# A change to a kernel

A Trainium2 kernel in raw Bass. Each change is traced through the code before it is run; then its result is given, and at the end why.

## The inputs

From the reference program:

~~~python
D_MODEL = 1024
BATCH = 1
SEQ = 512
DEPTH = 1
D_RNN = D_MODEL
RNN_HEADS = 8
RNN_BLOCK = D_RNN // RNN_HEADS
RNN_CONV = 4
RG_C = 8.0
ATT_HEADS = 8
HEAD_DIM = 128
ATT_WIDTH = ATT_HEADS * HEAD_DIM
Q_BLOCK = 128
D_FF = 3 * D_MODEL
FFN_CONV = 3
EPS = 1e-6
IN_SPLITS = (D_RNN, D_RNN, ATT_WIDTH, ATT_WIDTH, ATT_WIDTH, D_MODEL, D_MODEL)
D_IN = sum(IN_SPLITS)
CHUNK = 64
LEFT_CHUNKS = 8
BAND = LEFT_CHUNKS + 1
EPS_2 = 1e-5
D_FF_2 = 2816
SSD_HEADS = 16
SSD_HEAD_DIM = 64
SSD_INNER = SSD_HEADS * SSD_HEAD_DIM
SSD_GROUPS = 2
SSD_STATE = 128
CONV_WIDTH = 4
CONV_DIM = SSD_INNER + 2 * SSD_GROUPS * SSD_STATE
ATT_HEAD_DIM = 64
ATT_INNER = ATT_HEADS * ATT_HEAD_DIM
MAX_REL = 256
MIX_WIDTH = SSD_INNER + ATT_INNER
PROJ_DIM = SSD_INNER + CONV_DIM + SSD_HEADS + 3 * ATT_INNER
_drawn_inputs = setup_inputs
def setup_inputs(seed=0):
    out = dict(first_inputs(seed))
    for name, value in second_inputs(seed + 1).items():
        if name != "x":
            out[name + "_2"] = value
    return out
def setup_inputs(seed=0):
    import zlib
    import numpy as np
    out = dict(_drawn_inputs(seed))
    spreads = {}
    factors = {'conv_b': 4.909,
     'rg_ba': 37.598,
     'rg_bx': 8.0,
     'q_norm_g': 8.0,
     'k_norm_g': 8.0,
     'ffn_conv_b': 8.0,
     'ffn1_norm_2': 7.065,
     'mix_norm_2': 11.895,
     'conv_b_2': 29.282,
     'ssd_norm_2': 121.722,
     'rel_bias_2': 36.23,
     'ffn2_norm_2': 30.112,
     'final_norm_2': 22.394,
     'd_skip_2': 64.0}
    for name, (base, spread) in spreads.items():
        noise = np.random.default_rng([zlib.crc32(name.encode()), seed]).standard_normal(out[name].shape)
        drawn = base * np.exp(spread * noise) if base else spread * noise
        out[name] = __import__('jax').numpy.asarray(drawn.astype(out[name].dtype))
    for name, factor in factors.items():
        out[name] = (out[name] * factor).astype(out[name].dtype)
    return out
~~~

## The kernel

This version passes the check below. Parts that the changes do not touch are left out, as marked.

~~~python
import numpy as np
import concourse.bass as bass
from concourse import mybir
from contextlib import ExitStack
F32 = mybir.dt.float32
F32R = mybir.dt.float32r
BF16 = mybir.dt.bfloat16
ACT = mybir.ActivationFunctionType
ALU = mybir.AluOpType
AX = mybir.AxisListType
P = 128
S = 512
D = 1024
KD = D // P
HEADS = 8
NJ1 = 3 * D // P
NJ2 = 2816 // P
NT = S // P
RING = 4
BLOCKS = 8
UNIT = BLOCKS * P
ARENA_COLS = 26 * S + 264
EPS1 = 1e-6
EPS2 = 1e-5
NEG = -1e30
SEG_OFF = [0, 512, 1024, 896]
SEG_BANK = [(0, 0), (1, 0), (2, 0), (1, 384)]
SEG_W = [S - P * i for i in range(NT)]
# ... lines 29 to 35 stand in the diff
U_DN1 = U_UP1 + 2 * NJ1
U_UPA = U_DN1 + 24
U_DNA = U_UPA + 2 * NJ2
U_BC = U_DNA + 24
U_PAIR = U_BC + 5
PAIR_UNITS = 8
U_OUT2 = U_PAIR + 4 * PAIR_UNITS
# ... lines 43 to 48 stand in the diff
                       (U_PAIR, U_OUT2, 28), (U_OUT2, U_UPB, 12), (U_UPB, U_DNB, 2 * NJ2)):
    SPLIT_BEFORE[_to] = SPLIT_BEFORE[_from] + _n
Q, K, ADA0, V, ADA1, XR, ADA2, YR, ADA3, GA, GATES, GB = range(HEAD_UNITS)
HEAD_SPLIT = {Q: (0, 0), K: (1, 1), V: (2, 0), XR: (3, 1), YR: (4, 0), GA: (5, 1), GB: (6, 0),
              HEAD_UNITS + Q: (7, 0), HEAD_UNITS + K: (8, 1)}
HEAD_ADA = (ADA0, ADA1, ADA2, ADA3)
BIAS = 7
def split_at(base, loc):
    if base == U_HEAD:
        n, slot = HEAD_SPLIT[loc]
        return SPLIT_BEFORE[base] + n, slot
# ... lines 60 to 62 left out
def per_iteration(base, stride):
    return 7 if base in (U_HEAD, U_PAIR) else stride
# ... lines 65 to 69 left out
             ("ffn_conv_w", 3 * 48), ("ffn_conv_b", 48), ("ffn1_norm_2", 8), ("mix_norm_2", 8),
             ("conv_w_2", 48), ("conv_b_2", 12), ("d_skip_2", 8), ("ssd_norm_2", 8),
             ("ffn2_norm_2", 8), ("final_norm_2", 8), ("dt_bias_2", 1), ("a_log_2", 1)]
VEC = {}
_at = 0
for _name, _n in VEC_SIZES:
# ... lines 76 to 82 stand in the diff
            return ctx.enter_context(nc.sbuf_tensor(name, shape, dt))
        def sem(name):
            return ctx.enter_context(nc.semaphore(name))
        XT = sb("XT", [P, KD * S])
        HH = sb("HH", [P, KD * S], F32R)
        HL = sb("HL", [P, KD * S], F32R)
# ... lines 89 to 91 left out
        with ExitStack() as mixers:
            ARENA = mixers.enter_context(nc.sbuf_tensor("ARENA", [P, ARENA_COLS], F32))
            MIX = mixers.enter_context(nc.sbuf_tensor("MIX", [P, KD * S], F32))
# ... lines 95 to 98 left out
        ring = sb("ring", [P, RING, UNIT])
        WH = sb("WH", [P, 2, UNIT], F32R)
        WL = sb("WL", [P, 2, UNIT], F32R)
        vec = sb("vec", [P, N_VEC])
# ... lines 103 to 111 left out
        ADA = sb("ADA", [P, 4 * P])
# ... lines 113 to 116 left out
        ones = sb("ones", [P, P])
# ... lines 118 to 125 left out
        SS = sb("SS", [P, S])
        SQ = sb("SQ", [P, S])
        RT = sb("RT", [P, S])
        RS = sb("RS", [P, S])
# ... lines 130 to 181 left out
            d["YY"] = t(S)
            return d
        bank = [ctx.enter_context(nc.psum_tensor(f"bank{b}", [P, S], F32)) for b in range(8)]
        def v(name, k=0, n=1):
            return vec[:, VEC[name] + k:VEC[name] + k + n]
        def vd(name, k):
# ... lines 188 to 193 stand in the diff
        arrived = [sem(f"arrived{s}") for s in range(RING)]
        w_high = sem("w_high")
        w_low = sem("w_low")
        h_high = sem("h_high")
        h_low = sem("h_low")
# ... lines 199 to 205 stand in the diff
        vec_in_s = sem("vec_in_s")
        x_in_s = sem("x_in_s")
        out_s = sem("out_s")
        consts = sem("consts")
        pool_step = sem("pool_step")
        prep_a = sem("prep_a")
        prep_v = sem("prep_v")
        signs = sem("signs")
        mod_done = sem("mod_done")
        res_done = sem("res_done")
        sq_done = sem("sq_done")
        ss_done = sem("ss_done")
        ss_clear = sem("ss_clear")
        ms_done = sem("ms_done")
        rt_done = sem("rt_done")
        rc_done = sem("rc_done")
        dg_done = sem("dg_done")
        rs_done = sem("rs_done")
        h_mul = sem("h_mul")
        h_add = sem("h_add")
        up_act = sem("up_act")
        ff_done = sem("ff_done")
# ... lines 228 to 232 left out
        q = {n: sem("m1_" + n) for n in names}
        cgv_act = sem("cgv_act")
        cg_dve = sem("cg_dve")
        cv_dve = sem("cv_dve")
# ... lines 237 to 240 left out
                 "yms yrt yrc ydg yrs ynorm").split()
        r = {n: sem("m2_" + n) for n in names}
        block = ctx.enter_context(nc.Block())
        @block.sync
        def _(sp):
# ... lines 246 to 252 stand in the diff
                sp.dma_start(ring[:, u % RING, :], src).then_inc(arrived[u % RING], 16)
            def after_split(base, loc, i=0, stride=0):
                sp.wait_ge(w_low, i * per_iteration(base, stride) + (split_at(base, loc)[0] + 1))
                next_unit(base, loc, i, stride)
            def all_split(base, units, body=4):
# ... lines 258 to 274 stand in the diff
                        next_unit(U_HEAD, loc, h, HEAD_UNITS)
                    else:
                        after_split(U_HEAD, loc, h, HEAD_UNITS)
            all_split(U_OUT1, U_BC - U_OUT1)
            for j in range(5):
                after_split(U_BC, j)
            with sp.Fori(0, 4) as t:
                for loc in range(PAIR_UNITS):
                    if loc == BIAS:
                        sp.wait_ge(r["s_add"], t * 8 + 8)
                        next_unit(U_PAIR, loc, t, PAIR_UNITS)
                    else:
                        after_split(U_PAIR, loc, t, PAIR_UNITS)
            all_split(U_OUT2, N_UNITS - RING - U_OUT2)
            for k in range(0, KD, 2):
                sp.wait_ge(h_mul, 8 * (N_RES - 1) + k + 2)
                sp.dma_start(out[:, k * S:(k + 2) * S], XT[:, k * S:(k + 2) * S]).then_inc(out_s, 16)
            sp.wait_ge(out_s, 16 * KD // 2)
        @block.gpsimd
        def _(pool):
# ... lines 295 to 302 left out
            for t, value in ((ones, 1.0), (negones, -1.0), (negtri, -1.0), (ident, 0.0),
                             (identb, 0.0), (strictb, NEG), (chunkb, NEG)):
                step(nc.gpsimd.memset(t[:, :], value))
            keep(negtri[:, :], ALU.is_ge, 0.0, [[-1, P]], 1)
            keep(strictb[:, :], ALU.is_ge, 0.0, [[-1, P]], 1)
            keep(ident[:, :], ALU.not_equal, 1.0, [[-1, P]], 1)
            keep(identb[:, :], ALU.not_equal, 1.0, [[-1, P]], 1)
# ... lines 310 to 315 stand in the diff
                pool.wait_ge(w_high, i * per + (n + 1))
                nc.gpsimd.tensor_tensor(WL[:, slot, :], ring[:, u % RING, :], WH[:, slot, :].bitcast(F32),
                                        ALU.subtract).then_inc(w_low, 1)
            def split_units(first, end):
                start = U_OUT1 if first < U_PAIR else U_OUT2
                loops = (end - first) // 4
                if loops > 1:
                    with pool.Fori(0, loops) as i:
# ... lines 324 to 329 left out
            def lows(before):
                for k in range(POOL_TILES):
                    pool.wait_ge(h_high, before + k + 1)
                    nc.gpsimd.tensor_tensor(tile_of(HL, k), tile_of(MIX, k), tile_of(HH, k).bitcast(F32),
# ... lines 334 to 370 left out
        def _(pe):
            mm = nc.tensor.matmul
            def unit_wait(base, loc, i=0, stride=0):
                u = base + loc
                pe.wait_ge(arrived[u % RING], 16 * (u // RING + 1) + i * (16 * (stride // RING)))
            def blk(base, loc, b, n=1):
                return ring[:, (base + loc) % RING, b * P:(b + n) * P]
            def part(W, base, loc, b):
                return W[:, split_at(base, loc)[1], b * P:(b + 1) * P]
            def split_wait(base, loc, i=0, per=0):
                pe.wait_ge(w_low, i * per + (split_at(base, loc)[0] + 1))
# ... lines 382 to 386 left out
            def product(out_ap, base, loc, xh, xl, n, start=True, stop=True, ready=None):
                for k in range(n):
                    if ready is not None:
                        pe.wait_ge(h_high, ready + k + 1)
                    mm(out_ap, part(WL, base, loc, k), xh(k), start=(start and k == 0), stop=False)
                    mm(out_ap, part(WH, base, loc, k), xh(k), start=False, stop=False)
                for k in range(n):
                    if ready is not None:
                        low_wait(ready, k)
                    last = mm(out_ap, part(WH, base, loc, k), xl(k), start=False, stop=(stop and k == n - 1))
                return last
            def project(out_ap, base, loc, i=0, stride=0, ready=None):
                split_wait(base, loc, i, per_iteration(base, stride))
                product(out_ap, base, loc, lambda k: tile_of(HH, k), lambda k: tile_of(HL, k), KD,
                        ready=ready).then_inc(unit_done, 1)
            def token_sums(b):
                for t in range(NT):
                    last = mm(bank[b][:, t:t + 1], SS[:, t * P:(t + 1) * P], ones[:, 0:1], start=True, stop=True)
                return last
            def spread(b):
                return mm(bank[b][:, :], ones[:, :], RT[:, :], start=True, stop=True)
# ... lines 408 to 439 stand in the diff
            def head_rest(h):
                def proj(b, loc):
# ... lines 442 to 458 stand in the diff
                last.then_inc(q["v_tr"], 1)
                proj(5, YR)
                pe.wait_ge(q["qn_done"], h + 1)
                pe.wait_ge(q["kn_done"], h + 1)
                pe.wait_ge(q["v_evac"], 2 * h + 2)
                for i in (0, 1, 3, 2):
                    mm(seg_bank((2, 3, 4), i), M["KN"][:, i * P:(i + 1) * P], M["QN"][:, i * P:S],
                       start=(i != 3), stop=False, skip_group_check=True)
                    b, c = SEG_BANK[i]
# ... lines 468 to 474 stand in the diff
                pe.wait_ge(q["conv_done"], 4 * h + 4)
                pe.wait_ge(q["rk_done"], h + 1)
                mm(bank[1][:, :], blk(U_HEAD, GATES, 0), M["XC"], start=True, stop=True).then_inc(q["r_mm"], 1)
                pe.wait_ge(q["gy_done"], h + 1)
                mm(bank[5][:, :], blk(U_HEAD, GATES, 1), M["XC"], start=True, stop=True).then_inc(unit_done, 1)
# ... lines 480 to 483 left out
                for part_of_p in ("PH", "PL"):
                    if part_of_p == "PL":
                        pe.wait_ge(q["pl_done"], h + 1)
                    for i in range(NT):
                        for j in range(i, NT):
                            last = mm(seg_bank((2, 3, 4), i, (j - i) * P), (negtri_r if i == j else negones_r)[:, :],
                                      M[part_of_p][:, SEG_OFF[j]:SEG_OFF[j] + SEG_W[j]], start=False,
                                      stop=(part_of_p == "PL" and i == NT - 1), skip_group_check=True)
                last.then_inc(q["s_done"], 1)
            def head_out(h):
                pe.wait_ge(q["att_done"], 3 * h + 3)
                pe.wait_ge(q["sga_done"], h + 1)
                for i in range(NT):
                    last = mm(bank[7][:, i * P:S], M["VT"][:, i * P:(i + 1) * P],
                              M["AT"][:, SEG_OFF[i]:SEG_OFF[i] + SEG_W[i]], start=(i == 0), stop=(i == NT - 1))
                last.then_inc(q["pv_done"], 1)
# ... lines 500 to 511 left out
            def ffn(u_up, u_dn, nj, before, n_res, conv, ready):
# ... lines 513 to 524 left out
                with pe.Fori(0, 2) as i:
                    for m in range(4):
                        pe.wait_ge(res_done, i * 4 + (8 * n_res + m - 3))
                        for n in range(3):
# ... lines 529 to 531 left out
                            product(bank[4 + m][:, :], u_dn, 3 * m + n,
                                    lambda k: tile_of(FH, n * BLOCKS + k), lambda k: tile_of(FL, n * BLOCKS + k),
                                    min(BLOCKS, nj - n * BLOCKS), n == 0, n == 2).then_inc(unit_done, 1)
# ... lines 535 to 539 left out
            N = mixer2_tiles()
# ... lines 541 to 544 left out
            def g_product(g):
                for i in (0, 1, 3, 2):
                    last = mm(seg_bank((0, 1, 2), i), N["BT"][:, g * S + i * P:g * S + (i + 1) * P],
                              N["CT"][:, g * S + i * P:(g + 1) * S], start=(i != 3), stop=True, skip_group_check=True)
                last.then_inc(r["g_mm"], 1)
# ... lines 550 to 556 left out
            for t in range(NT):
                last = mm(bank[5][:, 64 + t * 16:64 + (t + 1) * 16], N["CS"][:, t * P:(t + 1) * P], ident[:, 0:16],
                          start=True, stop=True)
            last.then_inc(r["tr_dt"], 1)
# ... lines 561 to 565 left out
            def pair(t, is_last):
                def proj(b, loc):
                    project(bank[b][:, :], U_PAIR, loc, t, PAIR_UNITS)
                def source_rows(a, b):
                    pe.wait_ge(r["xs_silu"], 2 * t + a + 1)
                    for i in range(NT):
                        last = nc.tensor.transpose(bank[b][:, i * P:(i + 1) * P], N["XS"][a][:, i * P:(i + 1) * P], ident[:, :])
# ... lines 573 to 578 left out
                def head_y(a, hh, b):
                    pe.wait_ge(r["mm_done"], 4 * t + 2 * a + hh + 1)
                    for i in range(NT):
                        last = mm(bank[b][hh * 64:(hh + 1) * 64, i * P:S], N["XD"][a][:, i * P + hh * 64:i * P + (hh + 1) * 64],
                                  N[f"ED{hh}"][:, SEG_OFF[i]:SEG_OFF[i] + SEG_W[i]], start=(i == 0), stop=(i == NT - 1))
                    last.then_inc(r["y_mm"], 1)
                def scores(hh):
                    for i in (3, 2, 0, 1):
# ... lines 587 to 593 left out
                        last = mm(bank[b][:, c + w - P:c + w], identb[:, :], chunkb[:, :], start=False, stop=True,
                                  skip_group_check=True)
                    last.then_inc(r["s_mm"], 1)
                def turn(hh):
                    pe.wait_ge(r["s_nrm"], 8 * t + 4 * hh + 4)
                    for j in range(NT):
                        for i in range(j, NT):
# ... lines 601 to 603 left out
                            last = nc.tensor.transpose(bank[b][:, c + (i - j) * P:c + (i - j + 1) * P],
                                                       N["SC"][:, at:at + P], ident[:, :])
                    last.then_inc(r["t_mm"], 1)
                def values(hh):
                    pe.wait_ge(r["t_evac"], 6 * t + 3 * hh + 6)
                    for j in range(NT):
                        last = mm(bank[7][hh * 64:(hh + 1) * 64, j * P:S], N["V2"][:, j * P + hh * 64:j * P + (hh + 1) * 64],
                                  N["PT"][:, SEG_OFF[j]:SEG_OFF[j] + SEG_W[j]], start=(j == 0), stop=(j == NT - 1))
                    last.then_inc(r["pv_mm"], 1)
# ... lines 613 to 629 left out
                for i in range(NT):
                    last = nc.tensor.transpose(bank[1][:, i * P:(i + 1) * P], N["VF"][:, i * P:(i + 1) * P], ident[:, :])
                last.then_inc(r["v_tr"], 1)
# ... lines 633 to 644 left out
                if is_last:
                    pe.wait_ge(r["yss_done"], 8)
                    token_sums(4).then_inc(r["yms"], 1)
                    turn(1)
                    pe.wait_ge(r["ydg"], 1)
                    spread(4).then_inc(r["yrs"], 1)
# ... lines 651 to 660 left out
            for m in range(KD):
# ... lines 662 to 665 left out
                for k in range(12):
# ... lines 667 to 673 left out
                    xh, xl = (tile_of(MH, k), tile_of(ML, k)) if k < 4 else (tile_of(HH, k - 4), tile_of(HL, k - 4))
                    wh, wl = (part(W, U_OUT2, b // BLOCKS, b % BLOCKS) for W in (WH, WL))
                    mm(bank[m % 4][:, :], wl, xh, start=(k == 0), stop=False)
                    mm(bank[m % 4][:, :], wh, xh, start=False, stop=False)
                    last = mm(bank[m % 4][:, :], wh, xl, start=False, stop=(k == 11))
                    if b % BLOCKS == BLOCKS - 1:
                        last.then_inc(unit_done, 1)
                    elif k == 11:
                        last.then_inc(r["yms"], 1)
            sum_squares(4)
            ffn(U_UPB, U_DNB, NJ2, NJ1 + NJ2, 5, False, 48)
            sum_squares(5)
        @block.scalar
        def _(act):
            A = nc.scalar.activation
# ... lines 689 to 696 stand in the diff
                A(WH[:, split_at(base, loc)[1], :], ring[:, u % RING, :], ACT.Copy).then_inc(w_high, 1)
            def weights_only(base, units, body=4):
                with act.Fori(0, units // body) as i:
                    for j in range(body):
                        act.wait_ge(unit_done, i * body + (base + j + 1))
                        weight_high(base, j + 2, i, body)
            def high(n, col=None):
                for k in range(KD):
                    act.wait_ge(h_mul, 8 * n + k + 1)
                    if col is None:
                        A(tile_of(HH, k), tile_of(MIX, k), ACT.Copy).then_inc(h_high, 1)
                    else:
                        A(tile_of(HH, k), tile_of(MIX, k), ACT.Identity, bias=MOD[:, col + k:col + k + 1]).then_inc(h_high, 1)
            def high_of_mix(done, before):
                for k in range(KD):
                    act.wait_ge(done, before + k + 1)
                    A(tile_of(HH, k), tile_of(MIX, k), ACT.Copy).then_inc(h_high, 1)
# ... lines 714 to 720 left out
            A(lam_t[:, 8:16], lam_t[:, 0:8], ACT.Exp, scale=-1.0).then_inc(prep_a, 1)
            act.wait_ge(prep_a, 2)
            A(lam_t[:, 16:24], lam_t[:, 8:16], ACT.Ln, bias=one[:, :]).then_inc(prep_a, 1)
# ... lines 724 to 727 left out
            act.wait_ge(x_in_s, 16)
            for k in range(KD):
                A(tile_of(MIX, k), tile_of(XT, k), ACT.Square).then_inc(sq0_done, 1)
# ... lines 731 to 735 left out
            M = mixer1_tiles()
            with act.Fori(0, HEADS) as h:
                def finished(loc):
                    act.wait_ge(unit_done, h * HEAD_UNITS + (U_HEAD + loc + 1))
# ... lines 740 to 751 left out
                A(M["RQ"], bank[0][:, :], ACT.Sqrt, bias=eps1[:, :], scale=1.0 / P).then_inc(q["rq_done"], 1)
                act.wait_ge(q["k_ms"], h + 1)
                A(M["RK"], bank[1][:, :], ACT.Sqrt, bias=eps1[:, :], scale=1.0 / P).then_inc(q["rk_done"], 1)
                finished(XR)
                A(M["XR"][:, 3:3 + S], bank[7][:, :], ACT.Copy).then_inc(q["xr_evac"], 1)
# ... lines 757 to 766 left out
                A(M["EZ"], M["AZ"], ACT.Exp, scale=-1.0).then_inc(q["ez_done"], 1)
                act.wait_ge(q["ez_done"], h + 1)
                A(M["LP"], M["EZ"], ACT.Ln, bias=one[:, :]).then_inc(q["lnp_done"], 1)
# ... lines 770 to 772 left out
                A(M["RG"], bank[1][:, :], ACT.Sigmoid, bias=vd("rg_ba", h)).then_inc(q["rg_sig"], 1)
                finished(GATES)
                A(M["IG"], bank[5][:, :], ACT.Sigmoid, bias=vd("rg_bx", h)).then_inc(q["ig_sig"], 1)
                act.wait_ge(q["rg_sig"], h + 2)
                A(M["TH"], M["RG"], ACT.Tanh, scale=nc8[:, bass.ds(h, 1)]).then_inc(q["th_dec"], 1)
# ... lines 778 to 783 left out
                A(M["AD"], M["RG"], ACT.Exp, scale=c8[:, bass.ds(h, 1)]).then_inc(q["a_dec"], 1)
# ... lines 785 to 793 left out
            with act.Fori(0, NJ1 // 2) as i:
                for jl in range(2):
                    for n, T in ((0, CG), (1, CV)):
# ... lines 797 to 801 left out
                        A(T[:, jl, :], bank[2 * jl + n][:, :], ACT.Identity, bias=vd("ffn_conv_b", j),
                          scale=vd("ffn_conv_w", j + 2 * 48)).then_inc(cgv_act, 1)
# ... lines 804 to 825 left out
            N = mixer2_tiles()
            for n in range(4):
# ... lines 828 to 831 left out
                A(N["BC"], bank[n][:, :], ACT.Identity, bias=v("conv_b_2", 8 + n),
                  scale=v("conv_w_2", 3 * 12 + 8 + n)).then_inc(r["bc_conv"], 1)
                act.wait_ge(r["bc_tap"], 3 * n + 3)
                T = N["BT"] if n < 2 else N["CT"]
# ... lines 836 to 845 left out
            def conv(a, b, loc, t, it=0):
# ... lines 847 to 849 left out
                A(N["XS"][a], bank[b][:, :], ACT.Identity, bias=vd("conv_b_2", t + 4 * a),
                  scale=vd("conv_w_2", t + (3 * 12 + 4 * a))).then_inc(r["xs_conv"], 1)
# ... lines 852 to 877 left out
            def pair(t, is_last):
                def finished(loc):
                    act.wait_ge(unit_done, t * PAIR_UNITS + (U_PAIR + loc + 1))
# ... lines 881 to 913 left out
                if is_last:
                    act.wait_ge(r["yms"], 1)
                    A(RS[:, 0:NT], bank[4][:, 0:NT], ACT.Sqrt, bias=eps2[:, :], scale=1.0 / D).then_inc(r["yrt"], 1)
# ... lines 917 to 926 left out
                A(tile_of(MH, t), bank[7][:, :], ACT.Copy).then_inc(r["o_high"], 1)
# ... lines 928 to 931 left out
            for n in range(12):
                act.wait_ge(unit_done, U_OUT2 + n + 1)
# ... lines 934 to 938 left out
            for n in (20, 21):
                act.wait_ge(unit_done, U_DNB + n + 1)
# ... lines 941 to 943 left out
        def _(dve):
            V = nc.vector
            TT = V.tensor_tensor
            def STT(out_ap, in0, scalar, in1, op0, op1):
                return V.scalar_tensor_tensor(out=out_ap, in0=in0, scalar=scalar, in1=in1, op0=op0, op1=op1)
            def clear_ss(n):
                V.memset(SS[:, :], 0.0).then_inc(ss_clear, 1)
# ... lines 951 to 954 left out
            def low(k, before, x, shift=None):
                dve.wait_ge(h_high, before + k + 1)
                high = tile_of(HH, k).bitcast(F32)
                if shift is None:
                    TT(tile_of(HL, k), x, high, ALU.subtract).then_inc(h_low, 1)
                else:
                    STT(tile_of(HL, k), x, shift(k), high, ALU.add, ALU.subtract).then_inc(h_low, 1)
            def inverse_diagonal(recip_done, count, diag_done):
                V.reciprocal(RS[:, NT:2 * NT], RS[:, 0:NT]).then_inc(recip_done, 1)
                dve.wait_ge(recip_done, count)
                TT(RT[:, :].rearrange("p (i m) -> p i m", m=P), ident[:, :].unsqueeze(1).to_broadcast([P, NT, P]),
# ... lines 966 to 982 stand in the diff
                for k in range(POOL_TILES, KD):
                    low(k, before, tile_of(MIX, k))
            def residual(n, first_unit, per, gate, banks, one_more=None):
                clear_ss(CLEAR[n])
                with dve.Fori(0, 2) as i:
                    for m in range(4):
                        dve.wait_ge(unit_done, i * (4 * per) + (first_unit + per * (m + 1)))
                        x = tile_of(XT, i * 4 + m)
                        g = gate(i * 4 + m)
                        STT(x, bank[banks + m][:, :], g, x, ALU.mult, ALU.add).then_inc(res_done, 1)
# ... lines 993 to 995 left out
                        TT(SS[:, :], SS[:, :], SQ[:, :], ALU.add).then_inc(ss_done, 1)
                        dve.wait_ge(ss_done, i * 4 + (8 * n + m + 1))
            CLEAR = [0, 1, 2, 3, 5, 6]
            SQ_BEFORE = [0, 8, 16, 24, 40, 48]
            for s_, by in ((ff_done, 2), (cg_dve, 4), (cv_dve, 4), (q["yb_done"], 1), (r["y_skip"], 2), (r["yz_done"], 2), (r["xd_done"], 1),
                          (r["o_low"], 1)):
                dve.sem_inc(s_, by)
            M = mixer1_tiles()
# ... lines 1004 to 1032 stand in the diff
            TT(lam_t[:, 0:8], lam_t[:, 0:8], lam_t[:, 16:24], ALU.add).then_inc(prep_v, 1)
            dve.wait_ge(prep_v, 3)
            V.tensor_scalar(c8[:, :], lam_t[:, 0:8], -8.0, None, ALU.mult).then_inc(prep_v, 1)
            V.tensor_scalar(nc8[:, :], lam_t[:, 0:8], 8.0, None, ALU.mult).then_inc(prep_v, 1)
            V.tensor_scalar(qg[:, :], v("q_norm_g"), float(P) ** -0.5, None, ALU.mult).then_inc(prep_v, 1)
# ... lines 1038 to 1043 stand in the diff
            dve.wait_ge(prep_v, 8)
# ... lines 1045 to 1051 stand in the diff
                V.reciprocal(M["RSQ"], M["RQ"]).then_inc(q["rsq"], 1)
                dve.wait_ge(q["rsq"], h + 1)
                STT(M["QN"], M["QR"], qg[:, :], M["RSQ"], ALU.mult, ALU.mult).then_inc(q["qn_done"], 1)
                dve.wait_ge(q["rk_done"], h + 1)
                V.reciprocal(M["RSK"], M["RK"]).then_inc(q["rsk"], 1)
                dve.wait_ge(q["rsk"], h + 1)
                STT(M["KN"], M["KR"], v("k_norm_g"), M["RSK"], ALU.mult, ALU.mult).then_inc(q["kn_done"], 1)
                dve.wait_ge(q["xr_evac"], h + 1)
                V.tensor_scalar(M["XC"], M["XR"][:, 0:S], vd("conv_w", h), vd("conv_b", h), ALU.mult, ALU.add).then_inc(q["conv_done"], 1)
                for k in range(1, 4):
                    dve.wait_ge(q["conv_done"], 4 * h + k)
                    STT(M["XC"], M["XR"][:, k:k + S], vd("conv_w", h + 8 * k), M["XC"], ALU.mult, ALU.add).then_inc(q["conv_done"], 1)
                dve.wait_ge(q["lnp_done"], h + 1)
                for b, w, at in BANK_PART:
                    STT(M["PP"][:, at:at + w], bank[2 + b][:, 0:w], zero[:, :], M["LP"][:, at:at + w], ALU.max, ALU.add).then_inc(q["p_done"], 1)
# ... lines 1067 to 1069 left out
                TT(WL[:, 0, :], ring[:, (U_HEAD + HEAD_UNITS) % RING, :], WH[:, 0, :].bitcast(F32), ALU.subtract).then_inc(w_low, 1)
# ... lines 1071 to 1074 left out
                STT(M["M2"], M["A2"], one[:, :], M["TH"], ALU.add, ALU.mult).then_inc(q["m2_done"], 1)
# ... lines 1076 to 1082 left out
                V.tensor_tensor_scan(M["HS"], M["AD"], M["U"], 0.0, ALU.mult, ALU.add).then_inc(q["scan_done"], 1)
# ... lines 1084 to 1094 left out
                TT(tile_of(MIX, h), M["YA"], M["YB"], ALU.add).then_inc(q["mix_done"], 1)
            dve.wait_ge(unit_done, U_OUT1)
            TT(MOD[:, 16:48], bank[6][:, 16:48], v("ada_b", 16, 32), ALU.add).then_inc(mod_done, 1)
            dve.wait_ge(mod_done, 2)
            STT(G2[:, :], MOD[:, 32:40], one[:, :], v("norm2_g", 0, KD), ALU.add, ALU.mult).then_inc(prep_v, 1)
# ... lines 1100 to 1103 left out
            with dve.Fori(0, NJ1 // 2) as i:
                for jl in range(2):
                    for n, T, tap_done in ((0, CG, cg_dve), (1, CV, cv_dve)):
                        j = i * 2 + (jl + NJ1 * n)
                        dve.wait_ge(cgv_act, i * 4 + (2 * jl + n + 1))
                        for k in (1, 2):
                            STT(T[:, jl, k:S], bank[2 * jl + n][:, 0:S - k], vd("ffn_conv_w", j + (2 - k) * 48), T[:, jl, k:S],
                                ALU.mult, ALU.add).then_inc(tap_done, 1)
# ... lines 1112 to 1115 left out
                    TT(tile_of(FL, i * 2 + jl), TG[:, jl, :], tile_of(FH, i * 2 + jl).bitcast(F32), ALU.subtract).then_inc(ff_done, 1)
            residual(2, U_DN1, 3, lambda m: MOD[:, bass.ds(m + 40, 1)], 4)
            norm(2, lambda k: v("ffn1_norm_2", k), 24)
            def ffn(u_up, before):
                with dve.Fori(0, NJ2 // 2) as i:
                    for jl in range(2):
                        dve.wait_ge(unit_done, i * 4 + (u_up + 2 * jl + 2))
# ... lines 1123 to 1125 left out
                        TT(tile_of(FL, i * 2 + jl), TG[:, jl, :], tile_of(FH, i * 2 + jl).bitcast(F32), ALU.subtract).then_inc(ff_done, 1)
# ... lines 1127 to 1129 left out
            N = mixer2_tiles()
            for n in range(4):
                dve.wait_ge(r["bc_conv"], n + 1)
                for k in (1, 2, 3):
                    STT(N["BC"][:, k:S], bank[n][:, 0:S - k], v("conv_w_2", (3 - k) * 12 + 8 + n), N["BC"][:, k:S],
                        ALU.mult, ALU.add).then_inc(r["bc_tap"], 1)
                    dve.wait_ge(r["bc_tap"], 3 * n + k)
            dve.wait_ge(r["dt_ln"], 1)
            STT(N["DT"], N["DZ"], zero[:, :], N["DE"], ALU.max, ALU.add).then_inc(r["dt_sp"], 1)
            dve.wait_ge(r["dt_sp"], 1)
            V.tensor_scalar(N["LA"], N["DT"], aneg[:, :], None, ALU.mult).then_inc(r["dt_la"], 1)
# ... lines 1141 to 1163 left out
            def pair(t, is_last):
# ... lines 1165 to 1197 left out
                def biased_max(hh):
# ... lines 1199 to 1208 left out
                    for i in range(NT):
                        at, w = SEG_OFF[3 - i], (i + 1) * P
                        V.tensor_reduce(N["mx"][:, i:i + 1], N["SC"][:, at:at + w], AX.X, ALU.max).then_inc(r["s_max"], 1)
                    dve.wait_ge(r["s_max"], 8 * t + 4 * hh + 4)
                    V.tensor_scalar(N["nmx"], N["mx"], -1.0, None, ALU.mult).then_inc(r["s_neg"], 1)
                def normalise(hh):
                    dve.wait_ge(r["s_exp"], 8 * t + 4 * hh + 4)
                    V.reciprocal(N["rsm"], N["sm"]).then_inc(r["s_rec"], 1)
# ... lines 1217 to 1245 left out
                def ssd_norm(tiles):
                    for k in tiles:
                        STT(tile_of(MIX, k), tile_of(MIX, k), v("ssd_norm_2", k), bank[4][:, :], ALU.mult, ALU.mult).then_inc(r["ynorm"], 1)
# ... lines 1249 to 1256 left out
                TT(tile_of(ML, t), bank[7][:, :], tile_of(MH, t).bitcast(F32), ALU.subtract).then_inc(r["o_low"], 1)
# ... lines 1258 to 1264 left out
            for m in range(KD):
                if m % 2:
                    dve.wait_ge(unit_done, U_OUT2 + 12 * (m + 1) // BLOCKS)
# ... lines 1268 to 1270 left out
                STT(x, bank[m % 4][:, :], one[:, :], x, ALU.mult, ALU.add).then_inc(res_done, 1)
# ... lines 1272 to 1274 left out
                TT(SS[:, :], SS[:, :], SQ[:, :], ALU.add).then_inc(ss_done, 1)
# ... lines 1276 to 1280 left out
            dve.wait_ge(rs_done, 6)
            for k in range(KD):
                STT(tile_of(XT, k), tile_of(XT, k), v("final_norm_2", k), bank[7][:, :], ALU.mult, ALU.mult).then_inc(h_mul, 1)
def _blocks(w):
    k, m = w.shape
    return w.reshape(k // P, P, m // P, P).transpose(2, 0, 1, 3).reshape(-1, P, P)
def _units(blocks):
    pad = -len(blocks) % BLOCKS
    if pad:
        blocks = np.concatenate([blocks, np.zeros((pad, P, P), np.float32)])
    return blocks.reshape(-1, BLOCKS, P, P).transpose(0, 2, 1, 3).reshape(-1, P, UNIT)
def _down(w, nj):
    b = _blocks(w).reshape(KD, nj, P, P)
    full = np.zeros((KD, 3 * BLOCKS, P, P), np.float32)
    full[:, :nj] = b
    return _units(full.reshape(-1, P, P))
def lay_out(a):
# ... lines 1298 to 1304 stand in the diff
        of = {XR: 0, YR: 1, Q: 2, K: 3, V: 4, GA: 5, GB: 6}
        for loc in range(HEAD_UNITS):
            if loc in of:
                parts.append(win[of[loc], h:h + 1])
# ... lines 1309 to 1315 stand in the diff
    parts += [up.transpose(1, 0, 2, 3).reshape(-1, P, UNIT), _down(w["ffn_down"], NJ1)]
    def ffn2(n):
        both = np.stack([_units(_blocks(w[f"ffn{n}_w_gate_2"])), _units(_blocks(w[f"ffn{n}_w_up_2"]))], 1)
        return [both.reshape(-1, P, UNIT), _down(w[f"ffn{n}_w_down_2"], NJ2)]
    parts += ffn2(1)
    w2 = w["w_in_2"]
    z, xbc, dt, qkv = w2[:, :1024], w2[:, 1024:2560], w2[:, 2560:2576], w2[:, 2576:]
    z, xbc, qkv = (_units(_blocks(np.ascontiguousarray(y))) for y in (z, xbc, qkv))
    dtp = np.zeros((D, P), np.float32)
    dtp[:, :16] = dt
    parts += [xbc[8:12], _units(_blocks(dtp))]
    rel = np.clip(np.arange(P)[:, None] - (np.arange(S)[None, :] - 384), -256, 256) + 256
    bias = w["rel_bias_2"][:, rel]
    for t in range(4):
        b = bias[2 * t:2 * t + 2].transpose(1, 0, 2).reshape(1, P, UNIT)
        parts += [xbc[t:t + 1], z[t:t + 1], qkv[t:t + 1], qkv[4 + t:5 + t], xbc[4 + t:5 + t],
                  qkv[8 + t:9 + t], z[4 + t:5 + t], b]
    w_out = _blocks(w["w_out_2"]).reshape(KD, 12, P, P)
    parts.append(_units(np.concatenate([w_out[:, KD:], w_out[:, :KD]], 1).reshape(-1, P, P)))
    parts += ffn2(2)
    stream = np.concatenate(parts)
    assert stream.shape == (N_UNITS, P, UNIT), stream.shape
    def cols(x):
        return x.reshape(-1, P).T
    small = dict(w)
    small["d_skip_2"] = np.repeat(w["d_skip_2"], 64)
    for n in ("dt_bias_2", "a_log_2"):
        small[n] = np.concatenate([w[n], np.zeros(P - 16, np.float32)])
# ... lines 1344 to 1350 stand in the diff
    arrays = lay_out(inputs)
    nc = _bacc.Bacc("TRN2", target_bir_lowering=False, num_devices=1)
    args = [nc.dram_tensor("in_" + n, a.shape, F32, kind="ExternalInput").ap() for n, a in arrays.items()]
    out = nc.dram_tensor("result", (P, KD * S), F32, kind="ExternalOutput").ap()
    program(nc, *args, out)
    got = _run(nc, [{"in_" + n: a for n, a in arrays.items()}], core_ids=[0]).results[0]["result"]
    return np.ascontiguousarray(got.reshape(P, KD, S).transpose(2, 1, 0).reshape(1, S, D))
~~~

## The check

Each version is built for the chip and then run in the instruction-level simulator with its race detector on. The run must end, and the outputs must be finite and agree with the reference within bounds. A version can fail by a data race, a semaphore race, a deadlock, NaN or inf, wrong values, a read of memory that it has not written, or a refusal by the build. The simulator fills memory that was never written with NaN and refuses most reads of bytes that still belong to an earlier tile.

## Change 1, to the kernel above

~~~diff
--- before.py
+++ after.py
@@ -29,7 +29,7 @@
 BANK_PART = [(0, 512, 0), (1, 512, 512), (2, 256, 1024)]
 TRI = 1280
 U_ADA = 0
-U_HEAD = U_ADA + 16
+U_HEAD = U_ADA + RING
 HEAD_UNITS = 12
 U_OUT1 = U_HEAD + HEADS * HEAD_UNITS
 U_UP1 = U_OUT1 + 8
@@ -43,6 +43,10 @@
 U_UPB = U_OUT2 + 12
 U_DNB = U_UPB + 2 * NJ2
 N_UNITS = U_DNB + 24
+ADA_FIRST = 16
+ADA_BY_PE = (1, 4, 6, 9, 12, 14)
+ADA_BY_DVE = tuple(_c for _c in range(ADA_FIRST) if _c not in ADA_BY_PE)
+N_FIRST = len(ADA_BY_DVE)
 SPLIT_BEFORE = {U_HEAD: 0}
 for _from, _to, _n in ((U_HEAD, U_OUT1, 7 * HEADS), (U_OUT1, U_UP1, 8), (U_UP1, U_DN1, 2 * NJ1),
                        (U_DN1, U_UPA, 24), (U_UPA, U_DNA, 2 * NJ2), (U_DNA, U_BC, 24), (U_BC, U_PAIR, 5),
@@ -76,7 +80,7 @@
     VEC[_name] = _at
     _at += _n
 N_VEC = _at
-def program(nc, xt_in, vec_in, stream, out):
+def program(nc, xt_in, vec_in, ada_in, stream, out):
     ctx = ExitStack()
     with ctx:
         def sb(name, shape, dt=F32):
@@ -188,6 +192,8 @@
             return vec[:, bass.ds(k + VEC[name], 1)]
         def tile_of(T, m):
             return T[:, m * S:(m + 1) * S] if isinstance(m, int) else T[:, bass.ds(m * S, S)]
+        def first_unit(col):
+            return ring[:, col, :] if col < RING else ARENA[:, (col - RING) * UNIT:(col - RING + 1) * UNIT]
         def seg_bank(first, i, lo=0):
             b, c = SEG_BANK[i]
             return bank[first[b]][:, c + lo:c + SEG_W[i]]
@@ -199,7 +205,10 @@
         pool_low = sem("pool_low")
         ada_mul = sem("ada_mul")
         ada_sum = sem("ada_sum")
+        ada_arrived = sem("ada_arrived")
+        ada_col = sem("ada_col")
         sq0_done = sem("sq0_done")
+        sum0_done = sem("sum0_done")
         f_tmp = sem("f_tmp")
         f_high = sem("f_high")
         unit_done = sem("unit_done")
@@ -246,7 +255,11 @@
             sp.dma_start(vec[:, :], vec_in).then_inc(vec_in_s, 16)
             for u in range(RING):
                 sp.dma_start(ring[:, u, :], stream[u]).then_inc(arrived[u], 16)
-            sp.dma_start(XT[:, :], xt_in).then_inc(x_in_s, 16)
+            for i in range((ADA_FIRST - RING) // 2):
+                if i == 1:
+                    sp.dma_start(XT[:, :], xt_in).then_inc(x_in_s, 16)
+                two = slice(2 * i * UNIT, 2 * (i + 1) * UNIT)
+                sp.dma_start(ARENA[:, two], ada_in[:, two]).then_inc(ada_arrived, 16)
             def next_unit(base, loc, i, stride):
                 u = base + loc + RING
                 src = stream[u] if isinstance(i, int) else stream[bass.ds(i * stride + u, 1)].rearrange("a p n -> (a p) n")
@@ -258,17 +271,16 @@
                 with sp.Fori(0, units // body) as i:
                     for j in range(body):
                         after_split(base, j, i, body)
-            with sp.Fori(0, 4) as i:
-                for j in range(4):
-                    if j % 2 == 0:
-                        sp.wait_ge(ada_mul, i * 2 + (j // 2 + 1))
-                    else:
-                        sp.wait_ge(unit_done, i * 4 + (j + 1))
-                    next_unit(U_ADA, j, i, 4)
+            for col in range(RING):
+                if col in ADA_BY_DVE:
+                    sp.wait_ge(ada_mul, ADA_BY_DVE.index(col) + 1)
+                else:
+                    sp.wait_ge(unit_done, col + 1)
+                next_unit(U_ADA, col, 0, 0)
             with sp.Fori(0, HEADS) as h:
                 for loc in range(HEAD_UNITS):
                     if loc in HEAD_ADA:
-                        sp.wait_ge(ada_mul, h * 4 + (8 + HEAD_ADA.index(loc) + 1))
+                        sp.wait_ge(ada_mul, h * 4 + (N_FIRST + HEAD_ADA.index(loc) + 1))
                         next_unit(U_HEAD, loc, h, HEAD_UNITS)
                     elif loc == GATES:
                         sp.wait_ge(unit_done, h * HEAD_UNITS + (U_HEAD + loc + 1))
@@ -310,6 +322,12 @@
             keep(chunkb[:, :], ALU.is_ge, 0.0, [[0, P]], -1, base=63)
             keep(chunkb[:, :], ALU.is_ge, 0.0, [[1, P]], 0, base=-64)
             pool.sem_inc(consts, 1)
+            for k in range(1, KD):
+                pool.wait_ge(sq0_done, k + 1)
+                if k > 1:
+                    pool.wait_ge(sum0_done, k - 1)
+                nc.gpsimd.tensor_tensor(SS[:, :], tile_of(MIX, 0) if k == 1 else SS[:, :], tile_of(MIX, k),
+                                        ALU.add).then_inc(sum0_done, 1)
             def split(base, loc, n, i=0, stride=0, per=0):
                 u = base + loc
                 slot = split_at(base, loc)[1]
@@ -408,32 +426,33 @@
             def sum_squares(n):
                 pe.wait_ge(ss_done, 8 * (n + 1))
                 token_sums(7).then_inc(ms_done, 1)
-                pe.wait_ge(dg_done, n)
+                pe.wait_ge(dg_done, n + 1)
                 spread(7).then_inc(rs_done, 1)
             def ada(col, n, i=0, per=0):
                 pe.wait_ge(ada_sum, i * per + (n + 1))
                 mm(bank[6][:, bass.ds(col, 1)], ADA[:, (n % 4) * P:(n % 4 + 1) * P], ones[:, 0:1],
                    start=True, stop=True).then_inc(unit_done, 1)
-            def first_ada(i):
-                for j in range(4):
-                    col = bank[6][:, bass.ds(i * 4 + j, 1)]
-                    if j % 2 == 0:
-                        pe.wait_ge(ada_sum, i * 2 + (j // 2 + 1))
-                        last = mm(col, ADA[:, j * P:(j + 1) * P], ones[:, 0:1], start=True, stop=True)
-                    else:
-                        unit_wait(U_ADA, j, i, 4)
-                        for k in range(KD):
-                            last = mm(col, blk(U_ADA, j, k), v("c", k), start=(k == 0), stop=(k == KD - 1))
-                    last.then_inc(unit_done, 1)
             pe.wait_ge(consts, 1)
             pe.wait_ge(vec_in_s, 16)
-            first_ada(0)
-            for k in range(KD):
-                pe.wait_ge(sq0_done, k + 1)
-                last = mm(bank[7][:, :], ones[:, :], tile_of(MIX, k), start=(k == 0), stop=(k == KD - 1))
-            last.then_inc(ms_done, 1)
-            with pe.Fori(1, 4) as i:
-                first_ada(i)
+            for col in range(ADA_FIRST):
+                if col in ADA_BY_DVE:
+                    n = ADA_BY_DVE.index(col)
+                    pe.wait_ge(ada_sum, n + 1)
+                    last = mm(bank[6][:, col:col + 1], ADA[:, (n % 4) * P:(n % 4 + 1) * P], ones[:, 0:1], start=True, stop=True)
+                else:
+                    if col < RING:
+                        unit_wait(U_ADA, col)
+                    else:
+                        pe.wait_ge(ada_arrived, 16 * ((col - RING) // 2 + 1))
+                    for k in range(KD):
+                        last = mm(bank[6][:, col:col + 1], first_unit(col)[:, k * P:(k + 1) * P], v("c", k),
+                                  start=(k == 0), stop=(k == KD - 1))
+                last.then_inc(unit_done if col < RING else ada_col, 1)
+                if col == 10:
+                    pe.wait_ge(sum0_done, KD - 1)
+                    token_sums(7).then_inc(ms_done, 1)
+            pe.wait_ge(dg_done, 1)
+            spread(7).then_inc(rs_done, 1)
             M = mixer1_tiles()
             def head_q(h, ready):
                 project(bank[0][:, :], U_HEAD, Q, h, HEAD_UNITS, ready=ready)
@@ -442,17 +461,17 @@
                     project(bank[b][:, :], U_HEAD, loc, h, HEAD_UNITS)
                 pe.wait_ge(q["rg_sig"], h + 1)
                 proj(1, K)
-                ada(h * 4 + 16, 8, h, 4)
+                ada(h * 4 + (ADA_FIRST + 0), N_FIRST + 0, h, 4)
                 pe.wait_ge(q["ig_sig"], h + 1)
                 proj(5, V)
-                ada(h * 4 + 17, 9, h, 4)
+                ada(h * 4 + (ADA_FIRST + 1), N_FIRST + 1, h, 4)
                 pe.wait_ge(q["q_evac"], 2 * h + 2)
                 mm(bank[0][:, :], ones[:, :], M["QSQ"], start=True, stop=True).then_inc(q["q_ms"], 1)
                 pe.wait_ge(q["k_evac"], 2 * h + 2)
                 mm(bank[1][:, :], ones[:, :], M["KSQ"], start=True, stop=True).then_inc(q["k_ms"], 1)
                 pe.wait_ge(q["yb_done"], h + 1)
                 proj(7, XR)
-                ada(h * 4 + 18, 10, h, 4)
+                ada(h * 4 + (ADA_FIRST + 2), N_FIRST + 2, h, 4)
                 pe.wait_ge(q["v_evac"], 2 * h + 1)
                 for i in range(NT):
                     last = nc.tensor.transpose(bank[2][:, i * P:(i + 1) * P], M["VF"][:, i * P:(i + 1) * P], ident[:, :])
@@ -468,7 +487,7 @@
                     last = mm(bank[2 + b][:, c:c + P], identb[:, :], strictb[:, :], start=False,
                               stop=False, skip_group_check=True)
                 last.then_inc(q["z_done"], 1)
-                ada(h * 4 + 19, 11, h, 4)
+                ada(h * 4 + (ADA_FIRST + 3), N_FIRST + 3, h, 4)
                 pe.wait_ge(q["xr_evac"], h + 1)
                 proj(7, GA)
                 unit_wait(U_HEAD, GATES, h, HEAD_UNITS)
@@ -689,8 +708,7 @@
             def norm(n, eps):
                 A(sqrt_scratch[:, :], one[:, :], ACT.Sqrt)
                 act.wait_ge(ms_done, n + 1)
-                T, width = (RS, NT) if n else (RT, S)
-                A(T[:, 0:width], bank[7][:, 0:width], ACT.Sqrt, bias=eps[:, :], scale=1.0 / D).then_inc(rt_done, 1)
+                A(RS[:, 0:NT], bank[7][:, 0:NT], ACT.Sqrt, bias=eps[:, :], scale=1.0 / D).then_inc(rt_done, 1)
             def weight_high(base, loc, i=0, stride=0):
                 u = base + loc
                 act.wait_ge(arrived[u % RING], i * (16 * (stride // RING)) + 16 * (u // RING + 1))
@@ -966,17 +984,13 @@
                    RS[:, NT:2 * NT].unsqueeze(2).to_broadcast([P, NT, P]), ALU.mult).then_inc(diag_done, 1)
             def inverse(n):
                 dve.wait_ge(rt_done, n + 1)
-                if n:
-                    inverse_diagonal(rc_done, n, dg_done)
-                else:
-                    V.reciprocal(RS[:, :], RT[:, :]).then_inc(rs_done, 1)
+                inverse_diagonal(rc_done, n + 1, dg_done)
             def norm(n, gain, before, shift=None):
                 if n:
                     inverse(n)
                 dve.wait_ge(rs_done, n + 1)
-                inv = bank[7] if n else RS
                 for k in range(KD):
-                    STT(tile_of(MIX, k), tile_of(XT, k), gain(k), inv[:, :], ALU.mult, ALU.mult).then_inc(h_mul, 1)
+                    STT(tile_of(MIX, k), tile_of(XT, k), gain(k), bank[7][:, :], ALU.mult, ALU.mult).then_inc(h_mul, 1)
                 for k in range(POOL_TILES if before in POOL_LOW else 0, KD):
                     low(k, before, tile_of(MIX, k), shift)
             def low_of_mix(before):
@@ -1004,29 +1018,31 @@
             V.memset(eps1[:, :], EPS1)
             V.memset(eps2[:, :], EPS2)
             V.memset(zero[:, :], 0.0)
-            V.memset(M["XR"][:, 0:3], 0.0)
             V.memset(one[:, :], 1.0).then_inc(prep_v, 1)
             for s_ in (res_done, sq_done, ss_done):
                 dve.sem_inc(s_, 8)
             dve.wait_ge(vec_in_s, 16)
-            def ada(base, loc, n, i=0, stride=0, per=0):
-                u = base + loc
-                dve.wait_ge(arrived[u % RING], i * (16 * (stride // RING)) + 16 * (u // RING + 1))
+            def ada(unit, n, i=0, per=0):
                 TT(TG[:, :, :].rearrange("p a n -> p (a n)").rearrange("p (k m) -> p k m", m=P),
-                   ring[:, u % RING, :].rearrange("p (k m) -> p k m", m=P),
+                   unit.rearrange("p (k m) -> p k m", m=P),
                    v("c", 0, KD).unsqueeze(2).to_broadcast([P, KD, P]), ALU.mult).then_inc(ada_mul, 1)
                 dve.wait_ge(ada_mul, i * per + (n + 1))
-                slot = loc if base == U_ADA else n % 4
-                V.tensor_reduce(ADA[:, slot * P:(slot + 1) * P],
+                V.tensor_reduce(ADA[:, (n % 4) * P:(n % 4 + 1) * P],
                                 TG[:, :, :].rearrange("p a n -> p (a n)").rearrange("p (k m) -> p m k", m=P),
                                 AX.X, ALU.add).then_inc(ada_sum, 1)
                 dve.wait_ge(ada_sum, i * per + (n + 1))
-            for j in (0, 2):
-                ada(U_ADA, j, j // 2)
-            with dve.Fori(1, 4) as i:
-                for j in (0, 2):
-                    dve.wait_ge(unit_done, i * 4 + (j - 3))
-                    ada(U_ADA, j, j // 2, i, 4, 2)
+            for n, col in enumerate(ADA_BY_DVE):
+                if n >= 4:
+                    used = ADA_BY_DVE[n - 4]
+                    if used < RING:
+                        dve.wait_ge(unit_done, used + 1)
+                    else:
+                        dve.wait_ge(ada_col, used - RING + 1)
+                if col < RING:
+                    dve.wait_ge(arrived[col], 16)
+                else:
+                    dve.wait_ge(ada_arrived, 16 * ((col - RING) // 2 + 1))
+                ada(first_unit(col), n)
             dve.wait_ge(prep_a, 4)
             V.tensor_scalar(lam_t[:, 0:8], v("rg_lambda", 0, HEADS), -1.0, 0.0, ALU.mult, ALU.max).then_inc(prep_v, 1)
             dve.wait_ge(prep_v, 2)
@@ -1038,6 +1054,8 @@
             V.tensor_scalar(aneg[:, :], aneg[:, :], -1.0, None, ALU.mult).then_inc(prep_v, 1)
             inverse(0)
             dve.wait_ge(unit_done, U_HEAD)
+            dve.wait_ge(ada_col, ADA_FIRST - RING)
+            V.memset(M["XR"][:, 0:3], 0.0)
             TT(MOD[:, 0:16], bank[6][:, 0:16], v("ada_b", 0, 16), ALU.add).then_inc(mod_done, 1)
             dve.wait_ge(mod_done, 1)
             STT(G1[:, :], MOD[:, 8:16], one[:, :], v("norm1_g", 0, KD), ALU.add, ALU.mult).then_inc(prep_v, 1)
@@ -1045,7 +1063,9 @@
             norm(0, lambda k: G1[:, k:k + 1], 0, lambda k: MOD[:, k:k + 1])
             with dve.Fori(0, HEADS) as h:
                 def head_ada(j):
-                    ada(U_HEAD, HEAD_ADA[j], 8 + j, h, HEAD_UNITS, 4)
+                    u = U_HEAD + HEAD_ADA[j]
+                    dve.wait_ge(arrived[u % RING], h * (16 * (HEAD_UNITS // RING)) + 16 * (u // RING + 1))
+                    ada(ring[:, u % RING, :], N_FIRST + j, h, 4)
                 for j in range(4):
                     head_ada(j)
                 dve.wait_ge(q["rq_done"], h + 1)
@@ -1298,7 +1318,8 @@
     w = {k: np.asarray(x)[0] if k not in ("x", "c", "final_norm_2") else np.asarray(x) for k, x in a.items()}
     ada = _units(_blocks(w["ada_w"]))
     win = _units(_blocks(w["w_in"])).reshape(7, HEADS, P, UNIT)
-    parts = [ada[:16]]
+    parts = [ada[:RING]]
+    beside = ada[RING:ADA_FIRST].transpose(1, 0, 2).reshape(P, -1)
     for h in range(HEADS):
         gates = np.zeros((BLOCKS, P, P), np.float32)
         gates[0], gates[1] = w["rg_wa"][h], w["rg_wx"][h]
@@ -1309,7 +1330,7 @@
             elif loc == GATES:
                 parts.append(_units(gates))
             else:
-                m = 16 + 4 * h + HEAD_ADA.index(loc)
+                m = ADA_FIRST + 4 * h + HEAD_ADA.index(loc)
                 parts.append(ada[m:m + 1])
     parts.append(_units(_blocks(w["w_out"])))
     up = _units(_blocks(w["ffn_up"])).reshape(2, NJ1, P, UNIT)
@@ -1344,7 +1365,7 @@
     vec = np.concatenate([cols(small[n]) for n, _ in VEC_SIZES], 1)
     assert vec.shape == (P, N_VEC), vec.shape
     x = w["x"][0].T.reshape(KD, P, S).transpose(1, 0, 2).reshape(P, KD * S)
-    return {k: np.ascontiguousarray(y) for k, y in (("xt", x), ("vec", vec), ("stream", stream))}
+    return {k: np.ascontiguousarray(y) for k, y in (("xt", x), ("vec", vec), ("ada", beside), ("stream", stream))}
 def kernel(**inputs):
     import concourse.bacc as _bacc
     from concourse.bass_utils import run_bass_kernel_spmd as _run
~~~

### Trace

1. Hunks, in order.
- Constants: `U_HEAD` 16→4. New `ADA_BY_PE` = (1,4,6,9,12,14), `ADA_BY_DVE` = (0,2,3,5,7,8,10,11,13,15), `N_FIRST` = 10.
- `program` gains `ada_in`. `first_unit(col)` gives ring slots 0..3 or ARENA columns. New semaphores are `ada_arrived`, `ada_col` and `sum0_done`.
- SP: six 2-unit DMAs into ARENA, with XT second in line; four explicit ring refills; head wait base 8→`N_FIRST`.
- Pool: seven adds of MIX tiles into SS.
- PE: unrolled `ada` columns in bank 6, `token_sums(7)`, `spread(7)`; `sum_squares` waits `dg_done` at n+1; head `ada` indices start at 10.
- ACT: `norm` always reads 4 columns of bank 7 into RS.
- DVE: `inverse` is always diagonal, `norm` reads bank 7, `ada` takes a unit, the `XR` memset moves.
- Host: the stream starts with `ada[:RING]`; `beside` holds units 4..15.

2. Space and shape. ARENA_COLS = 26*512+264 = 13576. Twelve units need 12*1024 = 12288 columns, so they fit. `beside` is (12,P,1024) transposed to (P,12288). The DMA slices are [0:2048] to [10240:12288]. `first_unit(15)` is columns 11264:12288, the last unit. No bytes are unfilled.

3. Stream and `unit_done` counts. Ring columns 0..3 give four `unit_done` increments, and `U_HEAD` = 4. Every shown head threshold is relative to `U_HEAD`. Columns 4..15 increment `ada_col`, twelve in all. The stream drops 12 units and so does N_UNITS. 16 and 4 are both multiples of RING, so slot parity stays.

4. Ring refills. Col 0 waits `ada_mul` 1, col 1 waits `unit_done` 2, col 2 waits `ada_mul` 2, col 3 waits `ada_mul` 3. They load units 4..7, so Q is unit 4 in slot 0, with threshold 16*(4//4+1) = 32 on `arrived[0]`. The second DMA on each `arrived` is issued only after the slot's reader finished, so only one is in flight per semaphore.

5. ADA slots. DVE n=0..3 fill slots 0..3. At n=4, `used` = `ADA_BY_DVE[0]` = 0, waiting `unit_done` 1. At n=7, `used` = 5, waiting `ada_col` 2, which PE raises after col 5. At n=9, `used` = 8, waiting `ada_col` 5. Head n=10+j gives slots 2,3,0,1 on both engines, and DVE has already waited `ada_col` 12. Head h waits `ada_mul` and `ada_sum` at h*4+11+j, and SP uses the same number. Closed.

6. Does anything cycle? PE at col 10 waits DVE n=6, then `sum0_done` 7. Pool gets that from `sq0_done` 8, and ACT squares after `x_in_s`. DVE needs no `ms_done` inside its ten-unit loop. PE then takes columns 11..15 and only afterwards waits `dg_done` 1. DVE reaches `inverse(0)` after n=9 and `prep_a` 4. The lines of ACT that raise the last `prep_a` are left out, but no changed line sits before them. No cycle shows.

7. Pool sums. k=1 writes SS from MIX 0 and 1 after `sq0_done` 2. k=2 waits `sq0_done` 3 and `sum0_done` 1. k=7 waits 8 and 6. PE waits 7. Operands are SBUF fp32, legal for GpSimd. Each add uses the same partitions, and an in-place step has its semaphore wait. MIX is overwritten by `norm(0)` only after `rs_done`, which follows PE's wait on `sum0_done`. SS is next cleared by DVE far later, ordered through `ms_done` and `rt_done`.

8. Norm counters. `inverse(0)` makes `rc_done` and `dg_done` 1. For n=1 both reach 2, and PE waits `dg_done` n+1 = 2. For n=5 PE waits 6, and the last DVE wait is `rs_done` 6. Arithmetic: `token_sums` gives per-token sums on partitions, and ones.T @ diagonal broadcasts the reciprocal root. Same value as before.

9. Bank 7. PE writes 4 columns, ACT reads after `ms_done`, PE spreads after `dg_done`, which follows `rt_done`. DVE reads bank 7 for eight tiles. PE's next write there, `proj(7, XR)`, has `yb_done` pre-raised by 1, so could it start early? `head_q` on head 0 comes through `h_high`, raised behind `h_mul` 8. The call with `ready` for head 0 stands in left-out lines, but the first product cannot use HH otherwise. Bank 6 is read for MOD after `unit_done` 4 and `ada_col` 12, and PE's next column needs `ada_sum` 11, which DVE produces later.

10. ARENA reuse. `M["XR"][:, 0:3]` used to be cleared at the start, over bytes where units now land. The memset now follows `dve.wait_ge(ada_col, ADA_FIRST - RING)`, so both PE's reads and DVE's are over. ACT evacuates into M only after head products, which depend on `h_mul`. Closed.

11. `ada_arrived`. SP issues `sp.dma_start(ARENA[:, two], ada_in[:, two]).then_inc(ada_arrived, 16)` six times with no wait between any two. So up to six DMAs are in flight on one semaphore, whose total is 96. Readers do not wait for the total: PE at col 4 waits 16 and DVE at col 5 waits 16; cols 6,7 wait 32; cols 8,9 wait 48; cols 14,15 wait 96. Does 16 mean DMA 0 landed?

12. The Trainium skill, on why a DMA increments by 16, says each participating SDMA engine posts its own +1 as its part lands, and that two in-flight DMAs sharing one semaphore let a wait pass early because the later one's completions fill the count; it asks for one semaphore per in-flight slot. It also says completion on an HWDGE queue is not FIFO per issuing engine. Each transfer is 128 partitions, so k = 16. Example: 15 increments from DMA 0 and one from DMA 1 make 16 while one engine's partitions of columns 0:2048 are not written.

13. Does another line order them? XT between DMA 0 and DMA 1 has its own semaphore and SP does not wait on it. DVE's earlier `arrived` waits concern the ring. `ada_arrived` has no other wait on SP. Waits 16 to 80 are therefore each satisfiable by different increments; only 96 is exact. By contrast `out_s` is waited on only at its total, and ring slots have one semaphore each.

14. Ranking. Slot reuse, counters, banks and arithmetic close on printed lines. The one open fault is `ada_arrived`, met first at PE's col 4 or DVE's col 5. It is a wait that different DMAs' increments can meet, a semaphore race. The data race on ARENA is its consequence. Some doubt remains as to whether the detector treats DMAs of one queue as ordered. Expected: the check stops on a semaphore race on `ada_arrived`.

Verdict before the run: it fails with a semaphore race (chance of passing: 21 in 100).

### Result

The version failed with a semaphore race.

~~~text
SemaphoreRace: PE (I-738) waits for semaphore $111 ada_arrived >= 16, which can be met by SP (I-57) (incremented it to 16) and also by SP (I-63) (incremented it to 96): on hardware the wait may pass after either.
~~~

## Trying a fix

Steps 11 to 13 found this: PE waits `ada_arrived >= 16` at col 4, and the message's SP (I-57), to 16, and SP (I-63), to 96, match the first and last ARENA transfers. Each transfer must start only after the earlier ones have landed; an SP wait supplies that without more semaphores.

~~~diff
--- before.py
+++ after.py
@@ -259,4 +259,6 @@
                 if i == 1:
                     sp.dma_start(XT[:, :], xt_in).then_inc(x_in_s, 16)
+                if i:
+                    sp.wait_ge(ada_arrived, 16 * i)
                 two = slice(2 * i * UNIT, 2 * (i + 1) * UNIT)
                 sp.dma_start(ARENA[:, two], ada_in[:, two]).then_inc(ada_arrived, 16)
~~~

Before transfer i, SP waits for 16 * i, so every increment beyond a reader's threshold is ordered after those it counts. This covers all six thresholds on PE and DVE. XT still goes out before the first new wait, and those waits depend only on transfers, so no cycle arises. The ring refills are merely issued later. What remains is a second fault that the race hid, for instance in the SS sums, bank 7 or the ARENA reuse, whose left-out users cannot be checked. Chance of passing: 80 in 100.

The patched version passed the check.

The pass confirms that holding each `ARENA` load until the earlier ones have landed removes the race; the patched version was not run on a chip. The patch cures the fault but adds more order than needed: it gives up all overlap among the six loads and holds back the ring refills until the first five have landed. The cause's "Each transfer must start only after the earlier ones have landed" is too strong: one semaphore per load, waited on at 16, also suffices.

## Why change 1 failed

The deciding rule is that, where a wait counts DMA increments, an increment which the wait did not count is safe only when it is ordered after the wait or after the increments that the wait counted. Nothing ordered the six loads so. The Trainium skill's account of DMA completion says the same of a chip, and reports stale partitions observed on trn2 from this pattern. Before the change, each `ring` slot had its own `arrived` semaphore and was refilled only after its reader had finished.

The trace in hindsight. The forecast made before the first run was right. Steps 11 to 13 decided it and hold, as do the slot, `ada_col` and `sum0_done` counts in steps 5 to 7. The result settles the doubt in step 14 for this wait: the checker does not take the increments that SP's six loads make on `ada_arrived` as landing in the order of issue. Step 6 on `prep_a`, step 9 on the head 0 call and step 10 on the evacuations into `M` rest partly on left-out lines. The pass of the patched version fits them but settles nothing about a chip.

To carry over. When a change prefetches several blocks with back-to-back DMAs on one semaphore, check every wait below the total. Such a wait is safe only if every increment that it does not count is ordered after the wait or after the increments that it counts. For instance, give each such block its own semaphore, or hold the next DMA until the earlier ones have landed.
